# A change to a kernel

A Trainium2 kernel in raw Bass. Each change is traced through the code before it is run; then its result is given, and at the end why.

## The inputs

From the reference program:

~~~python
D_MODEL = 1024
BATCH = 1
SEQ = 256
DEPTH = 1
CHUNK = 64
MIX_WIDTH = D_MODEL
POOL_WIDTH = D_MODEL // 2
POOL_GROUPS = 4
POOL_GROUP_DIM = POOL_WIDTH // POOL_GROUPS
POOL_WINDOWS = (2, 4, 8, 16)
GDN_WIDTH = MIX_WIDTH - POOL_WIDTH
GDN_HEADS = 4
GDN_HEAD_DIM = GDN_WIDTH // GDN_HEADS
CONV_WIDTH = 4
D_FF = 4 * D_MODEL
EPS = 1e-6
IN_WIDTH = POOL_WIDTH + 4 * GDN_WIDTH + 2 * GDN_HEADS
DEPTH_2 = 2
N_MIXERS = 2
N_LAYERS_A = (DEPTH_2 + 1) // 2
N_LAYERS_B = DEPTH_2 // 2
SGU_BLOCK = 128
SGU_WIDTH = 2 * D_MODEL
SGU_GROUPS = 16
SGU_GROUP_DIM = SGU_WIDTH // SGU_GROUPS
RWKV_HEAD_DIM = 64
RWKV_HEADS = D_MODEL // RWKV_HEAD_DIM
DECAY_LORA = 64
AAA_LORA = 64
MV_LORA = 32
GATE_LORA = 128
FFN_HIDDEN = 4 * D_MODEL
RMS_EPS = 1e-6
LN_EPS = 1e-5
GN_EPS = 64e-5
_drawn_inputs = setup_inputs
def setup_inputs(seed=0):
    out = dict(first_inputs(seed))
    for name, value in second_inputs(seed + 1).items():
        if name != "x":
            out[name + "_2"] = value
    return out
def setup_inputs(seed=0):
    import zlib
    import numpy as np
    out = dict(_drawn_inputs(seed))
    spreads = {}
    factors = {'norm_mix': 2.822,
     'gdn_norm': 6.502,
     'norm_mlp': 3.088,
     'sgu_b_in_2': 4.931,
     'sgu_ln_g_2': 3.876,
     'sgu_ln_b_2': 8.0,
     'rwkv_w_lora_a_2': 8.0,
     'rwkv_w_lora_b_2': 8.0,
     'rwkv_a0_2': 5.141,
     'rwkv_ln_g_2': 5.074,
     'rwkv_ln_b_2': 8.0}
    for name, (base, spread) in spreads.items():
        noise = np.random.default_rng([zlib.crc32(name.encode()), seed]).standard_normal(out[name].shape)
        drawn = base * np.exp(spread * noise) if base else spread * noise
        out[name] = __import__('jax').numpy.asarray(drawn.astype(out[name].dtype))
    for name, factor in factors.items():
        out[name] = (out[name] * factor).astype(out[name].dtype)
    return out
~~~

## The kernel

This version passes the check below. Parts that the changes do not touch are left out, as marked.

~~~python
from contextlib import ExitStack
import concourse.bass as bass
import numpy as np
from concourse import mybir
F32 = mybir.dt.float32
F32R = mybir.dt.float32r
ALU = mybir.AluOpType
ACT = mybir.ActivationFunctionType
AX_X = mybir.AxisListType.X
P = 128
T = 256
D = 1024
KT = D // P
CH = T // P
EPS = 1e-6
FF = 4 * D
FCH = FF // 512
# ... lines 18 to 25 left out
UNIT = 2048
RING = 4
# ... lines 28 to 30 left out
U_SGU = U_FFN1 + 4 * FCH
U_SGO = U_SGU + 16
U_FFN2 = U_SGO + 8
U_LORA = U_FFN2 + 4 * FCH
# ... lines 35 to 77 left out
    def add(self, instruction):
        instruction.then_inc(self.semaphore, 1)
        self.n += 1
        return self.n
    def settle(self, n=None):
        self.engine.wait_ge(self.semaphore, self.n if n is None else n)
# ... lines 84 to 86 left out
def build_on(ctx, nc, dram, out, last_phase):
    def sb(name, shape, dtype=F32):
        return ctx.enter_context(nc.sbuf_tensor("sb_" + name, shape, dtype))
    def sem(name):
        return ctx.enter_context(nc.semaphore(name))
    PHASES = ["mixer", "ffn1", "sgu", "ffn2", "rwkv", "end"]
    on = {p: PHASES.index(p) <= PHASES.index(last_phase) for p in PHASES}
    n_units = {"mixer": U_FFN1, "ffn1": U_SGU, "sgu": U_FFN2, "ffn2": U_LORA, "rwkv": U_FFN3,
               "end": U_END}[last_phase]
    raw = [sb(f"raw{s}", [P, UNIT]) for s in range(RING)]
    whi = [sb(f"w_high{s}", [P, UNIT], F32R) for s in range(RING)]
    wlo = [sb(f"w_low{s}", [P, UNIT], F32R) for s in range(RING)]
    low_at = nc.sbuf_base - RING * UNIT * 4
    over_low = [nc.alloc_sbuf_tensor_at(f"sb_over_low{s}", [P, UNIT], F32, offset=low_at + 4 * UNIT * s)
                for s in range(RING)]
    x = sb("x", [P, KT, T])
    vec = sb("vectors", [P, NV])
    cm = sb("constants", [P, NCM])
    shared = sb("shared", [P, 3 * UNIT])
# ... lines 106 to 113 stand in the diff
    over_hid = place("over_hidden", 2 * UNIT, [P, UNIT])
    ARENA = 16896
    arena = sb("arena", [P, ARENA])
    arena_at = nc.sbuf_base - 4 * ARENA
    def in_arena(name, start, shape, dtype):
        return nc.alloc_sbuf_tensor_at("sb_" + name, shape, dtype, offset=arena_at + 4 * start)
    banks = ctx.enter_context(nc.psum_tensor("banks", [P, 4096], F32))
    bank = [banks[:, 512 * b:512 * b + 512] for b in range(8)]
    def carve(start, *shape):
        n = int(np.prod(shape))
        assert start + n <= ARENA, (start, n, ARENA)
        v = arena[:, start:start + n]
        if len(shape) == 2:
            v = v.rearrange("p (a b) -> p a b", b=shape[1])
        elif len(shape) == 3:
            v = v.rearrange("p (a b c) -> p a b c", b=shape[1], c=shape[2])
        return v
# ... lines 131 to 141 left out
    two = lambda ap: ap.rearrange("p (a b) -> p a b", a=2)
    def over(ap, n):
        return ap.rearrange("p (a b) -> p a b", a=1).broadcast_to([P, n, ap.shape[1]])
# ... lines 145 to 147 left out
    lo_done = sem("unit_low")
    w_used = sem("unit_used")
# ... lines 150 to 167 left out
    ss_done = sem("square_sums")
    r_done = sem("scales")
    x_done, x_tile = sem("residual"), sem("residual_last_but_one")
# ... lines 171 to 182 left out
    z_done = sem("gate_z")
    lt_ready = sem("l_transposed")
# ... lines 185 to 191 stand in the diff
    wo_done = sem("mixer_outputs_used")
    stored = sem("stored")
# ... lines 194 to 202 left out
    MX.sq = carve(10328, KT, T)
# ... lines 204 to 210 left out
    MX.Kd, MX.S = carve(14424, 4, P), carve(14936, 4, P)
    MX.qg = sb("keys_by_token", [P, 4, P])
    MX.rB = carve(15460, T)
# ... lines 214 to 218 left out
    MX.D = over_hid[:, 1024:2048]
# ... lines 220 to 233 left out
    FFN_U = [U_FFN1, U_FFN2, U_FFN3]
    IN_COLS = [4, 5, 2, 3, 0, 1, 6, 7, 8, 9]
# ... lines 236 to 243 stand in the diff
    SG = Buffers()
    SG.V = carve(0, CH, SGU_E)
    SG.U = carve(4096, GT, T)
    SG.sq = [carve(4096, KT, T), carve(6144, KT, T)]
    SG.ws = carve(8192, GT, P)
    SG.bv = carve(10240, SGU_E)
    SG.T = carve(12288, GT, P)
    SG.r = [carve(14336 + T * i, T) for i in range(2)]
    SG.ss = [carve(14848 + T * i, T) for i in range(2)]
    SG.g, SG.rc = sb("gating_norms", [P, KT]), sb("gating_scales", [P, CH])
    SG.y = [carve(14848 + 512 * i, 2, T) for i in range(2)]
    SG.stats = carve(15872, CH, 4, 6)
    SG.mv = carve(15920, CH, 2)
# ... lines 257 to 263 stand in the diff
    mask_done, rs_ps, norm_done = sem("spatial_masked"), sem("spatial_row_sums"), sem("normalised")
    g_done, x_folded, rc_ps, u_raw = (sem(n) for n in (
        "gating_norms", "gating_squares_folded", "gating_scales_in_psum", "u_in"))
    FFN_A = [A_FFN1, A_FFN2, A_FFN3]
    FFN_X = [X_MIX, X_SGU, X_RWKV]
    FFN_XO = [X_FFN1, X_FFN2, X_FFN3]
# ... lines 270 to 277 stand in the diff
    la_hi = [in_arena(f"lora_high{i}", 2056 + 4096 * i, [P, KT, 2 * P], F32R) for i in range(2)]
    la_lo = [in_arena(f"lora_low{i}", 4104 + 4096 * i, [P, KT, 2 * P], F32R) for i in range(2)]
    h_hi2, h_lo2 = (in_arena("mixer_input_" + n, o, [P, KT, T + 2], F32R) for n, o in (("high", 14368), ("low", 12296)))
    RW = Buffers()
    RW.H = carve(0, KT, T + 1)
    RW.V = carve(0, KT, T)
    RW.XS = carve(2056, KT, T)
    RW.XK = carve(10248, KT, T)
    RW.w0, RW.lb = over_hid[:, 0:D], over_hid[:, D:2 * D]
    RW.g_lb = carve(5128, D)
# ... lines 288 to 294 stand in the diff
    RW.R = carve(12296, KT, T)
    RW.PC = carve(14344, KT, CH, P + 1)
    RW.HG = carve(16408, T)
    RW.a = over_hid[:, :].rearrange("p (a b) -> p a b", b=T)
    RW.la_raw = arena[:, 12288:14336]
    RW.la_sc = [carve(4104 + 4096 * i, KT, 2 * P) for i in range(2)]
    RW.omm, RW.omka, RW.kk1k = carve(16664, 48), carve(16712, 8), carve(16720, 8)
    RW.pz, RW.stats, RW.mv, RW.rs = (carve(16728, 8), carve(16736, 8, 6), carve(16784, 8, 2), carve(16800, 8, 1))
    second = lambda s, h: raw[s][:, 1024 * h:1024 * h + 1024].rearrange("p (a b) -> p a b", b=P)
    small = lambda o, n: over_act[:, o:o + 8 * n].rearrange("p (a b) -> p a b", b=n)
    RW.W5, RW.X5, RW.L5 = small(0, 32), small(256, 32), small(512, 32)
    RW.W6, RW.X6, RW.L6 = small(1024, 64), small(1536, 64), small(2048, 64)
    later = lambda s, h: over_low[s][:, 1024 * h:1024 * h + 1024].rearrange("p (a b) -> p a b", b=P)
    RW.AK = [carve(14344, 8, P), later(0, 0), carve(14344, 8, P), second(3, 1)]
    RW.RK = [carve(7176, 8, P), later(1, 1), carve(7176, 8, P), second(3, 0)]
    RW.RB = [later(3, 0), later(0, 1), second(2, 0), carve(4104, 8, P)]
    RW.WTs = [small(2560, P), later(1, 0), small(2560, P), second(2, 1)]
    RW.YN = [small(3584, RN), small(3584, RN), carve(6152, 8, RN), carve(6664, 8, RN)]
    RW.RHS, RW.SA = carve(15368, 8, RN), carve(15880, 8, RN)
    RW.BON = over_act[:, 3584:4096].rearrange("p (a b) -> p a b", b=T)
    RW.tok, RW.Z = MX.qg, sb("state", [P, 2, P])
# ... lines 316 to 318 left out
    RW.DB, RW.LB, RW.WB = blocks(arena[:, 4104:5128]), blocks(arena[:, 6152:7176]), blocks(arena[:, 7176:8200])
    RW.WTB, RW.WWB = RW.DB, RW.LB
    RW.rB = RW.Z[:].rearrange("p a b -> p (a b)")
    RW.part = RW.Z[:].rearrange("p a b -> p (a b)")
    RW.KF = [RW.tok[:].rearrange("p a b -> p (a b)").rearrange("p (a b) -> p a b", b=T), carve(4104, 2, T),
             carve(4104 + 2 * T, 2, T)]
    RW.vtok = RW.XS.rearrange("p a b -> p (a b)").rearrange("p (m n) -> p m n", m=CH)
# ... lines 326 to 331 left out
    la_scaled, la_hi_done, la_lo_done = sem("lora_scaled"), sem("lora_high"), sem("lora_low")
# ... lines 333 to 368 left out
    def _(sp):
        def load(u, s, srcs, i=None, i_step=0):
            if i is None:
                if u >= RING:
                    sp.wait_ge(lo_done, u - RING + 1)
            else:
                sp.wait_ge(lo_done, i * i_step + (u - RING + 1))
            for dst, src in srcs:
                sp.dma_start(dst, src).then_inc(landed[s], 16)
        def inner(u, view, c):
            s = u % RING
            load(u, s, [(raw[s][:, :].rearrange("p (k n) -> p k n", k=KT), view[:, :, c * 256:c * 256 + 256])])
        def outer(u, view, k):
            s = u % RING
            load(u, s, [(two(raw[s][:, :]), view[:, k:k + 2, :])])
        def mlp(j, after_loop=lambda: None):
            up, down = ffn_v[j]
            u0 = FFN_U[j]
            if j == 2:
                sp.wait_ge(tail_ps, ps_at(3, "SA1"))
            inner(u0, up, 0)
            if j == 2:
                sp.wait_ge(tail_ps, ps_at(3, "Y"))
# ... lines 392 to 414 stand in the diff
                             (SG.T[:].rearrange("p a b -> p (a b)"), every(dram["sgu_b_s_2"].rearrange("a g i -> a (g i)")))):
                sp.dma_start(dst, src).then_inc(sgu_in, 16)
        def load_lora_first():
            sp.wait_ge(x_done, X_SGU + 4)
            v = RW.la_raw.rearrange("p (k n) -> p k n", k=KT)
            for dst, name in ((v[:, :, 0:64], "rwkv_w_lora_a_2"), (v[:, :, 64:P], "rwkv_a_lora_a_2"),
                              (v[:, :, P:2 * P], "rwkv_g_lora_a_2")):
                sp.dma_start(dst, by_k(dram[name][0])).then_inc(la_in, 16)
# ... lines 423 to 425 left out
        for j, c in enumerate(IN_COLS):
# ... lines 427 to 432 left out
            if j == 2:
                sp.dma_start(cm[:], dram["constants"]).then_inc(cm_in, 16)
# ... lines 435 to 476 left out
        chain = Chain(pool, pool_chain)
# ... lines 478 to 521 left out
    def _(act):
        chain = Chain(act, act_chain)
        def high(u, i=None):
            s = u % RING
            if type(i) is int:
                u, i = u + 4 * i, None
            if i is None:
                act.wait_ge(landed[s], landed_value(u))
                if u >= RING:
                    act.wait_ge(w_used, u - RING + 1)
            else:
                act.wait_ge(landed[s], i * 16 + landed_value(u))
                act.wait_ge(w_used, i * 4 + (u - RING + 1))
            nc.scalar.activation(whi[s][:], raw[s][:], ACT.Copy).then_inc(hi_done, 1)
        def rsqrt_of_sums(dst, ps, n, eps=EPS):
# ... lines 537 to 551 left out
        def x_squares(h):
            hs = slice(4 * h, 4 * h + 4)
# ... lines 554 to 597 left out
        chain.add(nc.scalar.activation(s[5], s[1], ACT.Exp, scale=-1.0))
        chain.add(nc.scalar.activation(s[4][:, 0, :], vcol("a_log", 0, 4), ACT.Exp))
        chain.settle()
        chain.add(nc.scalar.activation(s[2], s[2], ACT.Exp, scale=-1.0))
# ... lines 602 to 691 left out
        def mlp(j):
            u0, xd, h0 = FFN_U[j], FFN_X[j], FFN_H[j]
            for k in range(KT):
                act.wait_ge(x_done, xd + k // 2 + 1)
# ... lines 696 to 700 left out
                elif k in (0, 4):
                    act.wait_ge(wo_done, k // 4 + 1)
                elif k == 6:
                    act.wait_ge(w_used, u0)
                nc.scalar.activation(act_hi[:, k, :], x[:, k, :], ACT.Copy, scale=vcol(FFN_G[j], k)).then_inc(a_hi, 1)
            if j == 2:
                high(u0 + 1)
# ... lines 708 to 756 stand in the diff
            act.wait_ge(g_done, 1)
            for k in range(KT):
                act.wait_ge(x_done, X_FFN1 + k // 2 + 1)
                nc.scalar.activation(act_hi[:, k, :], x[:, k, :], ACT.Copy, scale=SG.g[:, k:k + 1]).then_inc(a_hi, 1)
            nc.scalar.activation(SG.sq[0][:], x[:], ACT.Square).then_inc(sq_done, 1)
            high(U_SGU + 2)
            for k in range(KT):
                last = nc.scalar.activation(SG.sq[1][:, k, :], x[:, k, :], ACT.Square, scale=vcol("norm_final", k))
            last.then_inc(sq_done, 1)
            high(U_SGU + 3)
            act.wait_ge(ss_done, SS["sgu"] + 1)
            rsqrt_of_sums(SG.r[0], bank[6][:, 0:T], D).then_inc(r_done, 1)
            act.wait_ge(norm_done, 1)
            rsqrt_of_sums(SG.r[1], SG.r[1], D).then_inc(r_done, 1)
# ... lines 771 to 803 left out
        if on["rwkv"]:
# ... lines 805 to 836 left out
            def key_scales(c):
                act.wait_ge(kn_ps, c + 1)
                ks = RW.a[:, 2 * c:2 * c + 2, :]
# ... lines 840 to 1026 left out
        if on["end"]:
            mlp(2)
# ... lines 1029 to 1035 stand in the diff
            act.wait_ge(ss_done, SS["final"] + 1)
            rsqrt_of_sums(FB.r2[2], bank[6][:, 0:T], D).then_inc(r_done, 1)
    @block.vector
    def _(dve):
        chain = Chain(dve, dve_chain)
        def low(u, i=None):
            s = u % RING
            dve.wait_ge(hi_done, u + 1 if i is None else i * 4 + (u + 1))
            nc.vector.tensor_tensor(wlo[s][:], raw[s][:], f32(whi[s][:]), ALU.subtract).then_inc(lo_done, 1)
# ... lines 1045 to 1248 left out
        for m in range(CH):
            dve.wait_ge(prod_ps, 3 + m)
            at = MX.AT[:, 4 * m:4 * m + 4, :]
# ... lines 1252 to 1285 left out
        def residual(c, bk, done, count):
            dve.wait_ge(done, count + c + 1)
            xs = x[:, 2 * c:2 * c + 2, :]
            nc.vector.tensor_tensor(xs, xs, two(bank[bk][:]), ALU.add).then_inc(x_done, 1)
# ... lines 1290 to 1298 left out
        def halved(sq, dst):
            for n in (4, 2):
                chain.add(nc.vector.tensor_tensor(sq[:, 0:n, :], sq[:, 0:n, :], sq[:, n:2 * n, :], ALU.add))
                chain.settle()
            return nc.vector.tensor_tensor(dst, sq[:, 0, :], sq[:, 1, :], ALU.add)
        def gating_low(c):
            for k in (2 * c, 2 * c + 1):
                dve.wait_ge(x_done, X_FFN1 + c + 1)
                dve.wait_ge(a_hi, A_SGU + k + 1)
# ... lines 1308 to 1317 stand in the diff
                nc.vector.scalar_tensor_tensor(h_lo2[:, k, 1:T + 1], x[:, k, :], vcol("norm_mix_g1", k),
                                               f32(h_hi2[:, k, 1:T + 1]), ALU.mult, ALU.subtract).then_inc(a_lo, 1)
        def mlp(j, after_sum=lambda c: None):
            u0, h0 = FFN_U[j], FFN_H[j]
            low(u0 + 2)
# ... lines 1323 to 1389 stand in the diff
                chain.add(nc.vector.tensor_scalar(RW.omka, vcol("k_a", 0, 8), -1.0, 1.0, ALU.mult, ALU.add))
                chain.add(nc.vector.tensor_scalar(RW.kk1k, vcol("k_k", 0, 8), 1024.0, None, ALU.mult))
                chain.settle()
                dve.wait_ge(la_in, 48)
            v = RW.la_raw.rearrange("p (k n) -> p k n", k=KT)
            for m, a, b in ((3, 0, 64), (4, 64, P), (5, P, 2 * P)):
                mu = (RW.omm[:, 8 * m:8 * m + 8], vcol("mu", 8 * m, 8))[n].rearrange("p (k n) -> p k n", n=1)
                last = nc.vector.tensor_tensor(RW.la_sc[n][:, :, a:b], v[:, :, a:b], mu.broadcast_to([P, KT, b - a]),
                                               ALU.mult)
            last.then_inc(la_scaled, 1)
        def accumulated(a0, c, u_end):
            if c < 3:
                dve.wait_ge(acc_ps, a0 + c + 1)
# ... lines 1403 to 1411 stand in the diff
                halved(SG.sq[v], SG.ss[v]).then_inc(x_folded, 1)
# ... lines 1413 to 1416 left out
            dve.wait_ge(r_done, RD["sgu"] + 1)
            dve.wait_ge(ss_done, SS["sgu"] + 2)
            chain.add(nc.vector.tensor_tensor(r2, r1, r1, ALU.mult))
            chain.settle()
            nc.vector.tensor_tensor(r2, r2, bank[7][:, 0:T], ALU.mult).then_inc(norm_done, 1)
            dve.wait_ge(r_done, RD["sgu"] + 2)
            nc.vector.tensor_tensor(r2, r2, r1, ALU.mult).then_inc(norm_done, 1)
# ... lines 1424 to 1439 left out
            for g in range(4):
# ... lines 1441 to 1447 left out
                cs = slice(g * 512, g * 512 + 512)
# ... lines 1449 to 1511 left out
            for c in range(4):
                accumulated(ACC_SGU, c, U_FFN2)
                xs = x[:, 2 * c:2 * c + 2, :]
                nc.vector.tensor_tensor(xs, xs, two(bank[2 + c][:]), ALU.add).then_inc(x_done, 1)
                if c and on["ffn2"]:
                    mlp_low(1, c - 1)
# ... lines 1518 to 1526 stand in the diff
            def mix(q, k, xs):
                mu = vcol("mu", 8 * MIXES[3 + q] + k)
                dve.wait_ge(xs_part, 8 * q + k + 1)
                nc.vector.scalar_tensor_tensor(xs[:, k, :], RW.H[:, k, 0:T], mu, xs[:, k, :], ALU.mult,
                                               ALU.add).then_inc(xs_done, 1)
            def mixed_low(q, k, xs):
# ... lines 1533 to 1555 left out
            def keys(c):
                cs = slice(2 * c, 2 * c + 2)
# ... lines 1558 to 1582 left out
            def bonus(q):
# ... lines 1584 to 1586 left out
                nc.vector.tensor_tensor(v, v, two(BONUS_BANK(q)[:]), ALU.mult).then_inc(bon_done, 1)
            for k in range(KT):
                nc.vector.scalar_tensor_tensor(RW.H[:, k, 1:T + 1], x[:, k, :], vcol("norm_mix_g1", k), RW.rB,
# ... lines 1590 to 1594 left out
                mixed_low(0, k, RW.XK)
# ... lines 1596 to 1603 stand in the diff
                nc.vector.tensor_tensor(dst[:, 1:T], dst[:, 1:T], RW.prev[i][:, 1:T], ALU.add).then_inc(la_mixed, 1)
            low(U_RKV + 3)
            dve.wait_ge(lora_in, 48)
            for n in range(4):
                dve.wait_ge(yw_ps, n + 1)
                cs = slice((n % 2) * 512, (n % 2) * 512 + 512)
                nc.vector.tensor_tensor(RW.LD[:, n // 2, cs], bank[2 + n][:], RW.w0[:, cs], ALU.add).then_inc(yw_sum, 1)
# ... lines 1611 to 1707 left out
            def gate(p):
                dve.wait_ge(yt_ps, p + 1)
                cs = slice(2 * p, 2 * p + 2)
# ... lines 1711 to 1793 left out
        if on["end"]:
# ... lines 1795 to 1800 left out
            for a, b in OUT_TILES:
                xs = x[:, a:b, :]
                nc.vector.tensor_tensor(xs, xs, over(FB.r2[2], b - a), ALU.mult).then_inc(x_done, 1)
    @block.tensor
    def _(pe):
        def split_matmul(dst, l_hi, l_lo, r_hi, r_lo, start, stop, **kw):
            nc.tensor.matmul(dst, l_lo, r_hi, start=start, stop=False, **kw)
            nc.tensor.matmul(dst, l_hi, r_lo, start=False, stop=False, **kw)
            return nc.tensor.matmul(dst, l_hi, r_hi, start=False, stop=stop, **kw)
        def project(u, b, a0=None):
# ... lines 1811 to 1813 left out
            for t in range(2):
                for k in range(KT):
                    if t == 0 and a0 is not None:
                        pe.wait_ge(a_lo, a0 + k + 1)
                    cs = slice(t * P, t * P + P)
# ... lines 1819 to 1822 left out
        def quarter(u, b, n):
# ... lines 1824 to 1828 left out
            cs = slice(t * P, t * P + P)
# ... lines 1830 to 1834 left out
        def project_by_tile(u, b, tile_used, a0=None):
# ... lines 1836 to 1838 left out
            for k in range(KT):
                for t in range(2):
                    cs = slice(t * P, t * P + P)
                    ins = split_matmul(bank[b][:, t * T:t * T + T], h[:, k, cs], l[:, k, cs], act_hi[:, k, :],
                                       act_lo[:, k, :], start=k == 0 and t == 0, stop=k == KT - 1,
                                       skip_group_check=True)
                ins.then_inc(tile_used if k < KT - 1 else w_used, 1)
        def project_low_last(u, b, a0):
            s = u % RING
            h, l = (w[s][:, :].rearrange("p (k n) -> p k n", k=KT) for w in (whi, wlo))
            parts = [(k, slice(t * P, t * P + P), bank[b][:, t * T:t * T + T], t) for t in range(2) for k in range(KT)]
            pe.wait_ge(lo_done, u + 1)
            for k, cs, dst, t in parts:
                pe.wait_ge(a_hi, a0 + k + 1)
                nc.tensor.matmul(dst, l[:, k, cs], act_hi[:, k, :], start=k == 0 and t == 0, stop=False,
                                 skip_group_check=True)
# ... lines 1855 to 1872 left out
        def first(j):
            h, l = (w[j][:, :].rearrange("p (k n) -> p k n", k=KT) for w in (whi, wlo))
            for t in range(2):
                cs = slice(t * P, t * P + P)
# ... lines 1877 to 2084 left out
        def mixed_out(c, ks, done=None):
# ... lines 2086 to 2088 left out
            for k in ks:
                pe.wait_ge(a_lo, A_OUT + k + 1)
                for t in range(2):
                    cs = slice(t * P, t * P + P)
# ... lines 2093 to 2099 left out
        for c in range(4):
            mixed_out(c, range(4))
            if c < 2:
# ... lines 2103 to 2106 left out
                last.then_inc(ss_done, 1)
        for c in range(4):
            mixed_out(c, range(4, KT))
        def accumulate(u, s, i=None, first=False, last=False):
            q = u % RING
            h, l = two(whi[q][:, :]), two(wlo[q][:, :])
            pe.wait_ge(lo_done, u + 1 if i is None else i * 4 + (u + 1))
            for n in range(KT):
                cs = slice(n * P, n * P + P)
                dst = bank[2 + n // 2][:, (n % 2) * T:(n % 2) * T + T]
                for k in range(2):
                    ins = split_matmul(dst, h[:, k, cs], l[:, k, cs], hid_hi[:, 2 * s + k, :], hid_lo[:, 2 * s + k, :],
                                       start=first and k == 0 and n % 2 == 0, stop=last and k == 1,
                                       skip_group_check=True)
                if last and n % 2 and n < KT - 1:
                    ins.then_inc(acc_ps, 1)
# ... lines 2123 to 2159 stand in the diff
            def row_sums(q):
                if q >= 2:
# ... lines 2162 to 2166 left out
            def square_sum(v):
                pe.wait_ge(x_folded, v + 1)
                nc.tensor.matmul(bank[6 + v][:, 0:T], ones, SG.ss[v], start=True, stop=True).then_inc(ss_done, 1)
# ... lines 2170 to 2223 left out
            for q in range(8):
                pe.wait_ge(h_lo, H_SGU + q + 1)
# ... lines 2226 to 2230 left out
        if on["rwkv"]:
            def input_sums(c):
                pe.wait_ge(sq_done, SQ["rwkv"] + c + 1)
                for k in (2 * c, 2 * c + 1):
                    ins = nc.tensor.matmul(bank[6][:, 0:T], ones, RW.sq[:, k, :], start=k == 0, stop=k == KT - 1)
                return ins
            def small_products(k):
# ... lines 2238 to 2246 stand in the diff
            input_sums(1)
            pe.wait_ge(la_lo_done, 2)
            pe.wait_ge(h_edge, 1)
            pe.wait_ge(x_done, X_FFN2 + 2)
            small_products(0)
            input_sums(2)
            input_sums(3).then_inc(ss_done, 1)
# ... lines 2254 to 2640 left out
~~~

## The check

Each version is built for the chip and then run in the instruction-level simulator with its race detector on. The run must end, and the outputs must be finite and agree with the reference within bounds. A version can fail by a data race, a semaphore race, a deadlock, NaN or inf, wrong values, a read of memory that it has not written, or a refusal by the build. The simulator fills memory that was never written with NaN and refuses most reads of bytes that still belong to an earlier tile.

## Change 1, to the kernel above

~~~diff
--- before.py
+++ after.py
@@ -106,8 +106,8 @@
     at = nc.sbuf_base - 3 * UNIT * 4
     def place(name, offset, shape, dtype=F32):
         return nc.alloc_sbuf_tensor_at("sb_" + name, shape, dtype, offset=at + 4 * offset)
-    act_hi = place("act_high", 0, [P, KT, T], F32R)
-    act_lo = place("act_low", UNIT, [P, KT, T], F32R)
+    act_parts = place("act_parts", 0, [P, 2, KT, T], F32R)
+    act_hi, act_lo = act_parts[:, 0], act_parts[:, 1]
     hid_hi = place("hidden_high", 2 * UNIT, [P, 4, T], F32R)
     hid_lo = place("hidden_low", 2 * UNIT + 4 * T, [P, 4, T], F32R)
     over_act = place("over_act", 0, [P, 2 * UNIT])
@@ -185,7 +185,9 @@
     inv_lt, inv_x_ps, inv_x, inv_d_ps = (sem(n) for n in (
         "inv_level", "inv_x_psum", "inv_x", "inv_d_psum"))
     inv_wt, inv_t_ps, inv_w = sem("inv_wt"), sem("inv_t_psum"), sem("inv_w")
-    up_ps, relu_done, h_hi, h_lo = sem("up_in_psum"), sem("relu"), sem("hidden_hi"), sem("hidden_lo")
+    h_hi, h_lo = sem("hidden_hi"), sem("hidden_lo")
+    half_copied, unit_taken, x_added = sem("half_copied"), sem("ffn_unit_taken"), sem("ffn_part_added")
+    last_tile = sem("ffn_last_tile_in_psum")
     acc_ps = sem("accumulated")
     out_used = sem("output_activation_used")
     sq_folded = sem("squares_folded")
@@ -236,8 +238,21 @@
     CONV_UNITS = [0, 1, 2, 3, 6, 7]
     OUT_BANKS = [4, 5, 2, 3]
     FB = Buffers()
-    FB.r, FB.h = carve(0, 4, T), carve(1024, 4, T)
+    FB.r, FB.h = carve(0, 2, T), carve(512, 2, T)
     FB.sq = carve(2048, KT, T)
+    slot_pair = place("hidden_slots_01", 2 * UNIT, [P, 2, 2, 2, T], F32R)
+    slot_arena = in_arena("hidden_slot_2", 1024, [P, 2, 2, T], F32R)
+    slot_own = sb("hidden_slot_3", [P, 2, 2, T], F32R)
+    FB.slots = [slot_pair[:, 0], slot_pair[:, 1], slot_arena[:], slot_own[:]]
+    FFN_ORDER = []
+    for _q in range(4):
+        FFN_ORDER += [("up", i) for i in range(4 * _q, 4 * _q + 4)]
+        FFN_ORDER += [("down", _q, n) for n in range(4)]
+    FFN_BANK = lambda m: 2 * (m % 3)
+    up_before = lambda m: sum(o[0] == "up" for o in FFN_ORDER[:m])
+    down_before = lambda m: sum(o[0] == "down" for o in FFN_ORDER[:m])
+    halves_at = lambda b: banks[:, 512 * b:512 * b + 1024].rearrange("p (t h n) -> p t h n", t=2, h=2)
+    tiles_at = lambda b: banks[:, 512 * b:512 * b + 1024].rearrange("p (t n) -> p t n", t=2)[:, :, 0:T]
     FB_AT = [14336, 10248, 14336]
     FB.r2, FB.ss = [carve(o, T) for o in FB_AT], [carve(o + T, T) for o in FB_AT]
     FB.t = [[carve(o + 512 + 512 * i, 2, T) for i in range(2)] for o in FB_AT]
@@ -257,7 +272,7 @@
     SG.rs = carve(15924, CH, 1)
     sgu_in = sem("gating_parameters_in")
     every = lambda row: row.broadcast_to([P, row.shape[1]])
-    r_sq = sem("relu_squared")
+    h_sq = sem("hidden_squared")
     v_raw, v_act, v_stat, u_act, vn_done = (sem(n) for n in (
         "v_in", "v_activated", "v_statistics", "u_activated", "v_normalised"))
     y_done, sp_ps, t_done = sem("gated"), sem("spatial_in_psum"), sem("spatial_shift")
@@ -270,8 +285,7 @@
     FFN_G = ["norm_mlp", "norm_ffn_g0", "norm_ffn_g1"]
     FFN_H = [0, 24, 40]
     H_SGU = 16
-    FFN_ACC = [0, 6, 9]
-    ACC_SGU = 3
+    ACC_SGU = 0
     SS = {"mixer": 0, "ffn1": 7, "sgu": 8, "ffn2": 10, "rwkv": 11, "ffn3": 12, "final": 13}
     SQ = {"mixer": 0, "ffn1": 7, "sgu": 8, "ffn2": 10, "rwkv": 11, "ffn3": 15, "final": 16}
     RD = {"sgu": 7, "rwkv": 9, "final": 10}
@@ -288,7 +302,7 @@
     RW.IP = carve(6152, KT, CH, P)
     RW.HW = carve(6152, T)
     RW.K = carve(8200, KT, T)
-    RW.sq = carve(0, KT, T)
+    RW.sq = over_act[:, 0:UNIT].rearrange("p (a b) -> p a b", b=T)
     RW.prev = [carve(4104 + T * i, T) for i in range(2)]
     RW.A = carve(10248, KT, T)
     RW.LD = carve(12296, CH, D)
@@ -392,23 +406,17 @@
             inner(u0 + 1, up, 1)
             if j == 2:
                 sp.wait_ge(tail_ps, ps_at(3, "Y"))
-            def chunk(i):
-                for q in range(4):
-                    u = u0 + 2 + q
-                    s = u % RING
-                    if q < 2:
-                        load(u, s, [(raw[s][:, :].rearrange("p (k n) -> p k n", k=KT),
-                                     up[:, :, bass.ds(i * 512 + (512 + q * 256), 256)])], i, 4)
-                    else:
-                        load(u, s, [(two(raw[s][:, :]), down[:, bass.ds(i * 4 + (q - 2) * 2, 2), :])], i, 4)
-            if j == 1 and on["rwkv"]:
-                chunk(0)
-                load_lora_first()
-            with sp.Fori(1 if j == 1 and on["rwkv"] else 0, FCH - 1) as i:
-                chunk(i)
-            after_loop()
-            outer(u0 + 4 * FCH - 2, down, 4 * FCH - 4)
-            outer(u0 + 4 * FCH - 1, down, 4 * FCH - 2)
+            for m in range(2, len(FFN_ORDER)):
+                if m == 6 and j == 1 and on["rwkv"]:
+                    load_lora_first()
+                if m == len(FFN_ORDER) - 2:
+                    after_loop()
+                kind, *at = FFN_ORDER[m]
+                if kind == "up":
+                    inner(u0 + m, up, at[0])
+                else:
+                    q, n = at
+                    inner(u0 + m, down[:, 8 * q:8 * q + 8, :], n)
         def load_sgu():
             sp.wait_ge(x_done, X_MIX + 4)
             for dst, src in ((SG.ws[:], dram["w_s_t"]), (SG.bv[:], every(dram["sgu_b_in_2"][0:1, SGU_E:])),
@@ -708,49 +716,33 @@
             high(u0 + 2)
             nc.scalar.activation(FB.sq[:], x[:], ACT.Square).then_inc(sq_done, 1)
             high(u0 + 3)
-            def relu(i, s):
-                act.wait_ge(w_used, i * 4 + (u0 - 2 + s + 1))
-                act.wait_ge(h_lo, i * 2 + (h0 - 2 + s + 1))
-                nc.scalar.activation(FB.r[:, 2 * s:2 * s + 2, :], two(bank[s][:]), ACT.Relu).then_inc(relu_done, 1)
-            def square(i, s):
-                act.wait_ge(relu_done, i * 2 + (16 * j + s + 1))
-                if not (type(i) is int and i == 0):
-                    act.wait_ge(w_used, i * 4 + (u0 + s + 1))
-                nc.scalar.activation(hid_hi[:, 2 * s:2 * s + 2, :], FB.r[:, 2 * s:2 * s + 2, :], ACT.Square)\
-                    .then_inc(h_hi, 1)
-            for s in range(2):
-                act.wait_ge(w_used, u0 + s + 1)
-                nc.scalar.activation(FB.r[:, 2 * s:2 * s + 2, :], two(bank[s][:]), ACT.Relu).then_inc(relu_done, 1)
-            high(u0 + 4)
-            high(u0 + 5)
-            def body(i, last=False):
-                for s in range(2):
-                    square(i, s)
-                high(u0 + 6, i)
-                high(u0 + 7, i)
-                for s in range(2):
-                    relu(i + 1, s)
-                if not last:
-                    high(u0 + 8, i)
-                    high(u0 + 9, i)
-            def body_end(s):
-                square(FCH - 1, s)
-                if u0 + 4 * FCH < n_units:
-                    high(u0 + 4 * FCH + s)
-            body(0)
-            if j == 1 and on["rwkv"]:
-                for i in range(1, FCH - 2):
-                    body(i)
-                    if i in (2, 3):
-                        n = i - 2
-                        act.wait_ge(la_scaled, n + 1)
-                        nc.scalar.activation(la_hi[n][:], RW.la_sc[n], ACT.Copy).then_inc(la_hi_done, 1)
-            else:
-                with act.Fori(1, FCH - 2) as i:
-                    body(i)
-            body(FCH - 2, last=True)
-            for s in range(2):
-                body_end(s)
+            def copy_half(m):
+                act.wait_ge(w_used, u0 + m + 1)
+                if FFN_ORDER[m][0] == "up":
+                    act.wait_ge(h_sq, 16 * j + up_before(m))
+                    dst = FB.r
+                else:
+                    d = down_before(m)
+                    if d == 14:
+                        act.wait_ge(x_done, FFN_XO[j] + 1)
+                    elif d >= 2:
+                        act.wait_ge(x_added, 12 * j + min(d - 1, 12))
+                    dst = FB.t[j][d % 2]
+                nc.scalar.activation(dst, halves_at(FFN_BANK(m))[:, :, 1, :], ACT.Copy).then_inc(half_copied, 1)
+            def hidden_high(m):
+                i = FFN_ORDER[m][1]
+                act.wait_ge(h_sq, 16 * j + i + 1)
+                nc.scalar.activation(FB.slots[i % 4][:, 0], FB.h, ACT.Copy).then_inc(h_hi, 1)
+            for m in range(len(FFN_ORDER) - 1):
+                copy_half(m)
+                if m + 4 < len(FFN_ORDER) or (m + 4 < len(FFN_ORDER) + 2 and u0 + m + 4 < n_units):
+                    high(u0 + m + 4)
+                if FFN_ORDER[m][0] == "up":
+                    hidden_high(m)
+                if j == 1 and on["rwkv"] and m in (14, 18):
+                    n = (m - 14) // 4
+                    act.wait_ge(la_scaled, n + 1)
+                    nc.scalar.activation(la_hi[n][:], RW.la_sc[n], ACT.Copy).then_inc(la_hi_done, 1)
         if on["ffn1"]:
             mlp(0)
         if on["sgu"]:
@@ -1029,7 +1021,7 @@
             for c in range(3):
                 act.wait_ge(x_done, X_FFN3 + c + 1)
                 nc.scalar.activation(FB.sq[:, 2 * c:2 * c + 2, :], x[:, 2 * c:2 * c + 2, :], ACT.Square).then_inc(sq_done, 1)
-            act.wait_ge(x_tile, 1)
+            act.wait_ge(x_tile, 3)
             nc.scalar.activation(FB.sq[:, 6, :], x[:, 6, :], ACT.Square).then_inc(sq_done, 1)
             act.wait_ge(x_done, X_FFN3 + 4)
             nc.scalar.activation(FB.sq[:, 7, :], x[:, 7, :], ACT.Square).then_inc(sq_done, 1)
@@ -1308,10 +1300,9 @@
                 nc.vector.scalar_tensor_tensor(act_lo[:, k, :], x[:, k, :], SG.g[:, k:k + 1], f32(act_hi[:, k, :]),
                                                ALU.mult, ALU.subtract).then_inc(a_lo, 1)
         def mixer_low(c):
-            if c < 0:
+            if c == 0:
                 nc.vector.memset(f32(h_hi2[:, :, 0:1]), 0.0)
                 nc.vector.memset(f32(h_lo2[:, :, 0:1]), 0.0).then_inc(h_edge, 1)
-                return
             for k in (2 * c, 2 * c + 1):
                 dve.wait_ge(x_done, X_FFN2 + c + 1)
                 dve.wait_ge(a_hi, A_RWKV + k + 1)
@@ -1323,67 +1314,68 @@
             low(u0 + 3)
             dve.wait_ge(sq_done, SQ[("ffn1", "ffn2", "ffn3")[j]] + 1)
             halved(FB.sq, FB.ss[j]).then_inc(sq_folded, 1)
-            low(u0 + 4)
-            low(u0 + 5)
-            def hidden(i, then=lambda s: None):
-                for s in range(2):
-                    hs = slice(2 * s, 2 * s + 2)
-                    dve.wait_ge(relu_done, i * 2 + (16 * j + s + 1))
-                    nc.vector.tensor_tensor(FB.h[:, hs, :], FB.r[:, hs, :], FB.r[:, hs, :], ALU.mult).then_inc(r_sq, 1)
-                for s in range(2):
-                    hs = slice(2 * s, 2 * s + 2)
-                    dve.wait_ge(h_hi, i * 2 + (h0 + s + 1))
-                    dve.wait_ge(r_sq, i * 2 + (16 * j + s + 1))
-                    nc.vector.tensor_tensor(hid_lo[:, hs, :], FB.h[:, hs, :], f32(hid_hi[:, hs, :]), ALU.subtract)\
-                        .then_inc(h_lo, 1)
-                    then(s)
-            def body(i, last):
-                hidden(i)
-                low(u0 + 6, i)
-                low(u0 + 7, i)
-                if not last:
-                    low(u0 + 8, i)
-                    low(u0 + 9, i)
-            if j == 1 and on["rwkv"]:
-                for i in range(FCH - 2):
-                    body(i, False)
-                    if i in (1, 2):
-                        scale_lora(i - 1)
-                    elif i in (3, 4):
-                        n = i - 3
+            def token_scale():
+                dve.wait_ge(ss_done, SS[("ffn1", "ffn2", "ffn3")[j]] + 1)
+                chain.add(nc.vector.tensor_scalar(FB.r2[j], bank[6][:, 0:T], 1.0 / D, EPS, ALU.mult, ALU.add))
+                chain.settle()
+                chain.add(nc.vector.reciprocal(FB.r2[j], FB.r2[j]))
+            def add_half(m, t):
+                dve.wait_ge(half_copied, 31 * j + m + 1)
+                nc.vector.tensor_tensor(t, t, halves_at(FFN_BANK(m))[:, :, 0, :], ALU.add).then_inc(unit_taken, 1)
+                dve.wait_ge(unit_taken, 31 * j + m + 1)
+            def up_taken(m):
+                add_half(m, FB.r)
+                nc.vector.scalar_tensor_tensor(FB.h, FB.r, 0.0, FB.r, ALU.max, ALU.mult).then_inc(h_sq, 1)
+            def hidden_low(m):
+                i = FFN_ORDER[m][1]
+                slot = FB.slots[i % 4]
+                dve.wait_ge(h_hi, h0 + i + 1)
+                nc.vector.tensor_tensor(slot[:, 1], FB.h, f32(slot[:, 0]), ALU.subtract).then_inc(h_lo, 1)
+            def down_taken(m):
+                q, n = FFN_ORDER[m][1:]
+                t = FB.t[j][down_before(m) % 2]
+                add_half(m, t)
+                chain.add(nc.vector.tensor_tensor(t, t, over(FB.r2[j], 2), ALU.mult))
+                if q:
+                    dve.wait_ge(x_added, 12 * j + 4 * (q - 1) + n + 1)
+                chain.settle()
+                xs = x[:, 2 * n:2 * n + 2, :]
+                nc.vector.tensor_tensor(xs, xs, t, ALU.add).then_inc(x_done if q == 3 else x_added, 1)
+            for m in range(len(FFN_ORDER) - 1):
+                if FFN_ORDER[m][0] == "up":
+                    up_taken(m)
+                else:
+                    down_taken(m)
+                u = u0 + m + 3
+                if m and (m + 3 < len(FFN_ORDER) or (m + 3 < len(FFN_ORDER) + 2 and u < n_units)):
+                    low(u)
+                if FFN_ORDER[m][0] == "up":
+                    hidden_low(m)
+                if m == 3:
+                    token_scale()
+                if j == 1 and on["rwkv"]:
+                    if m in (8, 12):
+                        scale_lora((m - 8) // 4)
+                    elif m in (16, 20):
+                        n = (m - 16) // 4
                         dve.wait_ge(la_hi_done, n + 1)
                         nc.vector.tensor_tensor(la_lo[n][:], RW.la_sc[n], f32(la_hi[n][:]), ALU.subtract)\
                             .then_inc(la_lo_done, 1)
-            else:
-                with dve.Fori(0, FCH - 2) as i:
-                    body(i, False)
-            dve.wait_ge(ss_done, SS[("ffn1", "ffn2", "ffn3")[j]] + 1)
-            chain.add(nc.vector.tensor_scalar(FB.r2[j], bank[6][:, 0:T], 1.0 / D, EPS, ALU.mult, ALU.add))
-            chain.settle()
-            chain.add(nc.vector.reciprocal(FB.r2[j], FB.r2[j]))
-            body(FCH - 2, True)
-            hidden(FCH - 1, lambda s: low(u0 + 4 * FCH + s) if u0 + 4 * FCH < n_units else None)
-            chain.settle()
-            for c in range(4 if j < 2 else 3):
-                accumulated(FFN_ACC[j], c, u0 + 4 * FCH)
-                t = FB.t[j][c % 2]
-                if c >= 2:
-                    dve.wait_ge(x_done, FFN_XO[j] + c - 1)
-                chain.add(nc.vector.tensor_tensor(t, two(bank[2 + c][:]), over(FB.r2[j], 2), ALU.mult))
+            for c in range(3):
+                after_sum(c)
+            t, b = FB.t[j][1], FFN_BANK(len(FFN_ORDER) - 1)
+            dve.wait_ge(x_added, 12 * j + 12)
+            dve.wait_ge(x_done, FFN_XO[j] + 2)
+            for i in range(2):
+                if i:
+                    dve.wait_ge(w_used, u0 + len(FFN_ORDER))
+                else:
+                    dve.wait_ge(last_tile, j + 1)
+                chain.add(nc.vector.tensor_tensor(t[:, i, :], tiles_at(b)[:, i, :], FB.r2[j], ALU.mult))
                 chain.settle()
-                xs = x[:, 2 * c:2 * c + 2, :]
-                nc.vector.tensor_tensor(xs, xs, t, ALU.add).then_inc(x_done, 1)
-                after_sum(c)
-            if j == 2:
-                accumulated(FFN_ACC[j], 3, u0 + 4 * FCH)
-                t = FB.t[j][1]
-                dve.wait_ge(x_done, FFN_XO[j] + 2)
-                for i in range(2):
-                    chain.add(nc.vector.tensor_tensor(t[:, i, :], two(bank[5][:])[:, i, :], FB.r2[j], ALU.mult))
-                for i in range(2):
-                    chain.settle(chain.n - 1 + i)
-                    nc.vector.tensor_tensor(x[:, 6 + i, :], x[:, 6 + i, :], t[:, i, :], ALU.add)\
-                        .then_inc(x_done if i else x_tile, 1)
+                nc.vector.tensor_tensor(x[:, 6 + i, :], x[:, 6 + i, :], t[:, i, :], ALU.add)\
+                    .then_inc(x_done if i else x_tile, 1)
+            after_sum(3)
         def scale_lora(n):
             if n == 0:
                 chain.add(nc.vector.tensor_scalar(RW.omm, vcol("mu", 0, 48), -1.0, 1.0, ALU.mult, ALU.add))
@@ -1403,9 +1395,8 @@
             else:
                 dve.wait_ge(w_used, u_end)
         if on["ffn1"]:
-            mlp(0, lambda c: gating_low(c - 1) if c and on["sgu"] else None)
+            mlp(0, lambda c: gating_low(c) if on["sgu"] else None)
         if on["sgu"]:
-            gating_low(3)
             r1, r2 = SG.r
             def fold(v):
                 dve.wait_ge(sq_done, SQ["sgu"] + v + 1)
@@ -1518,9 +1509,8 @@
             if on["ffn2"]:
                 mlp_low(1, 3)
         if on["ffn2"]:
-            mlp(1, lambda c: mixer_low(c - 1) if on["rwkv"] else None)
+            mlp(1, lambda c: mixer_low(c) if on["rwkv"] else None)
         if on["rwkv"]:
-            mixer_low(3)
             dve.wait_ge(r_done, RD["rwkv"] + 1)
             chain.add(nc.vector.memset(RW.H[:, :, 0:1], 0.0))
             by_chunk = lambda t: t.rearrange("p a (m b) -> p a m b", m=CH)
@@ -1596,8 +1586,8 @@
             low(U_RKV + 2)
             dve.wait_ge(lora_ps, 1)
             for i, dst in enumerate((RW.HW, RW.HG)):
-                chain.add(nc.vector.tensor_tensor(dst, bank[2 + i][:, 0:T], RW.rB, ALU.mult))
-                chain.add(nc.vector.tensor_tensor(RW.prev[i][:, 1:T], bank[2 + i][:, T + 1:2 * T], RW.rB[:, 0:T - 1],
+                chain.add(nc.vector.tensor_tensor(dst, bank[4 + i][:, 0:T], RW.rB, ALU.mult))
+                chain.add(nc.vector.tensor_tensor(RW.prev[i][:, 1:T], bank[4 + i][:, T + 1:2 * T], RW.rB[:, 0:T - 1],
                                                   ALU.mult))
             for i, dst in enumerate((RW.HW, RW.HG)):
                 chain.settle(chain.n if i else chain.n - 2)
@@ -2123,37 +2113,62 @@
             ins.then_inc(w_used, 1)
         def mlp(j):
             u0, h0, a0 = FFN_U[j], FFN_H[j], FFN_A[j]
-            def up(u, s, i=None, first=False):
-                q = u % RING
-                h, l = (w[q][:, :].rearrange("p (k n) -> p k n", k=KT) for w in (whi, wlo))
-                pe.wait_ge(lo_done, u + 1 if i is None else i * 4 + (u + 1))
-                if i is not None:
-                    pe.wait_ge(relu_done, i * 2 + (16 * j + s + 1))
+            def wide(dst, l_hi, l_lo, parts, start, stop):
+                nc.tensor.matmul(two(dst), l_hi, parts, start=start, stop=False, skip_group_check=True)
+                return nc.tensor.matmul(dst[:, T:2 * T], l_lo, parts[:, 0, :], start=False, stop=stop,
+                                        skip_group_check=True)
+            def begin(m):
+                q = (u0 + m) % RING
+                pe.wait_ge(lo_done, u0 + m + 1)
+                if m >= 3:
+                    pe.wait_ge(unit_taken, 31 * j + m - 2)
+                return (w[q][:, :].rearrange("p (k n) -> p k n", k=KT) for w in (whi, wlo))
+            def up(m):
+                h, l = begin(m)
                 for t in range(2):
                     for k in range(KT):
-                        if first and t == 0 and s == 0:
+                        if m == 0 and t == 0:
                             pe.wait_ge(a_lo, a0 + k + 1)
                         cs = slice(t * P, t * P + P)
-                        ins = split_matmul(bank[s][:, t * T:t * T + T], h[:, k, cs], l[:, k, cs], act_hi[:, k, :],
-                                           act_lo[:, k, :], start=k == 0, stop=k == KT - 1)
+                        ins = wide(bank[FFN_BANK(m) + t], h[:, k, cs], l[:, k, cs], act_parts[:, :, k, :],
+                                   start=k == 0, stop=k == KT - 1)
                 ins.then_inc(w_used, 1)
-            def body(i, first=False):
-                for s in range(2):
-                    up(u0 + 2 + s, s, i)
-                if first:
+            def hidden_of(q, k):
+                return FB.slots[k // 2][:, :, k % 2, :]
+            def down(m, ks=range(KT)):
+                q = FFN_ORDER[m][1]
+                h, l = begin(m)
+                pe.wait_ge(h_lo, h0 + 4 * q + ks[-1] // 2 + 1)
+                for t in range(2):
+                    for k in ks:
+                        cs = slice(t * P, t * P + P)
+                        ins = wide(bank[FFN_BANK(m) + t], h[:, k, cs], l[:, k, cs], hidden_of(q, k),
+                                   start=k == 0, stop=k == KT - 1)
+                if ks[-1] == KT - 1:
+                    ins.then_inc(w_used, 1)
+            def down_last(m):
+                h, l = begin(m)
+                for t in range(2):
+                    for k in range(KT):
+                        cs, parts = slice(t * P, t * P + P), hidden_of(3, k)
+                        ins = split_matmul(bank[FFN_BANK(m) + t][:, 0:T], h[:, k, cs], l[:, k, cs], parts[:, 0, :],
+                                           parts[:, 1, :], start=k == 0, stop=k == KT - 1)
+                    ins.then_inc(w_used if t else last_tile, 1)
+            for m0 in range(0, len(FFN_ORDER), 8):
+                for m in range(m0, m0 + 4):
+                    up(m)
+                if m0 == 0:
                     pe.wait_ge(sq_folded, j + 1)
                     nc.tensor.matmul(bank[6][:, 0:T], ones, FB.ss[j], start=True, stop=True).then_inc(ss_done, 1)
-                for s in range(2):
-                    pe.wait_ge(h_lo, i * 2 + (h0 + s + 1))
-                    accumulate(u0 + 4 + s, s, i, first=first and s == 0)
-            up(u0, 0, first=True)
-            up(u0 + 1, 1)
-            body(0, first=True)
-            with pe.Fori(1, FCH - 1) as i:
-                body(i)
-            for s in range(2):
-                pe.wait_ge(h_lo, h0 + 2 * FCH - 2 + s + 1)
-                accumulate(u0 + 4 * FCH - 2 + s, s, last=s == 1)
+                down(m0 + 4, range(6))
+                down(m0 + 5, range(6))
+                down(m0 + 4, range(6, KT))
+                down(m0 + 5, range(6, KT))
+                down(m0 + 6)
+                if m0 + 7 < len(FFN_ORDER) - 1:
+                    down(m0 + 7)
+                else:
+                    down_last(m0 + 7)
         if on["ffn1"]:
             mlp(0)
         if on["sgu"]:
@@ -2238,9 +2253,9 @@
                 pe.wait_ge(a_lo, A_RWKV + k + 1)
                 for b in range(2):
                     ns = slice(b * P, b * P + P)
-                    split_matmul(bank[2 + b][:, 0:T], la_hi[0][:, k, ns], la_lo[0][:, k, ns], h_hi2[:, k, 1:T + 1],
+                    split_matmul(bank[4 + b][:, 0:T], la_hi[0][:, k, ns], la_lo[0][:, k, ns], h_hi2[:, k, 1:T + 1],
                                  h_lo2[:, k, 1:T + 1], start=k == 0, stop=k == KT - 1, skip_group_check=True)
-                    ins = split_matmul(bank[2 + b][:, T:2 * T], la_hi[1][:, k, ns], la_lo[1][:, k, ns], h_hi2[:, k, 0:T],
+                    ins = split_matmul(bank[4 + b][:, T:2 * T], la_hi[1][:, k, ns], la_lo[1][:, k, ns], h_hi2[:, k, 0:T],
                                        h_lo2[:, k, 0:T], start=False, stop=k == KT - 1, skip_group_check=True)
                 return ins
             input_sums(0)
~~~

### Trace

1. Hunks in order.
 - `act_parts` [P,2,KT,T] replaces the two act tensors.
 - `relu_done` and `up_ps` go; `half_copied`, `unit_taken`, `x_added`, `last_tile` come.
 - FB.r and FB.h shrink. Four hidden slots, `FFN_ORDER`, `FFN_BANK` and two PSUM views are added.
 - `h_sq` replaces `r_sq`; ACC_SGU becomes 0.
 - RW.sq moves to over_act.
 - SP loads `down` by columns. ACT, DVE and PE mlp bodies are rewritten.
 - x_tile wait is 3. mixer_low and gating_low call sites move.
 - The lora sums move from banks 2,3 to 4,5.

2. Placement. `act_parts` covers floats 0..4096 of shared, the bytes of the former pair. `slot_pair` is 2·2·2·256 = 2048 floats at 4096..6144, inside 3·UNIT. `slot_arena` is 1024..2048, after FB.r 0..512 and FB.h 512..1024, before FB.sq at 2048 and la_hi[0] at 2056. `slot_own` adds 4096 bytes. NV, NCM and other allocations are left out, so no SBUF total can be formed.

3. Arithmetic. For up, `matmul(two(dst), l_hi, parts)` gives hi·hi in columns 0..255 and hi·lo in 256..511. The second matmul adds lo·hi to the upper half. The start clears the bank's bits at k=0, and that same matmul writes all 512 columns, so the rest accumulate. The lower half never gets stop. The Trainium skill says last_mm has no observable effect, and the matmuls pass skip_group_check. Halves sum to the three products of the former split. `(r max 0)*r` is relu squared.

4. Indices. Up i yields hidden chunks 2i and 2i+1 in slot i%4. Down q loads `down[:, 8*q:8*q+8, :]`, and `hidden_of(q,k)` reads slot k//2, part k%2. At q=0,k=5: slot 2, chunk 5. At q=3,k=7: slot 3, chunk 31. Output n covers x tiles 2n and 2n+1. They agree.

5. Bank reuse. Units 0,1,2 use banks 0-1, 2-3, 4-5. `begin(m)` waits `31*j+m-2`: m=3 needs unit 0 taken, m=16 needs unit 13, m=31 needs unit 28, whose banks are 2,3. The loops cover 31 units, so the base 31j is right. DVE's add follows `half_copied`, hence ACT and DVE do not read one bank together. Could units 1 and 2 at mlp start meet old readers? Unit 0 waits all eight a_lo values, produced after every residual read of banks 2..5. For unit 31, bank 2 is read after `last_tile` while PE writes bank 3.

6. FB.r and FB.h reuse. ACT's copy at an up waits `h_sq 16j+up_before(m)`, so at m=8 it waits for four squares. DVE overwrites FB.h only after hidden_low, which waited for ACT's h_hi. Slot 0 is rewritten at m=8 after w_used for unit 8. PE issues units 4..7 earlier, and the skill's TensorE page has matmuls complete in program order. This is ordered.

7. t buffers. Down d uses t[d%2]. At d=2 the wait is x_added 1, at d=12 it is 11, at d=13 it is 12. At d=14 the previous user is d=12 at m=28, which increments x_done, and the code waits XO+1. The final d=15 waits x_done XO+2. Every value names use d-2. x_added rises 12 per mlp; x_done rises 3+1=4. x_tile rises once per mlp, so 3 is the third.

8. Does `down_taken(4)` read FB.r2 before the reciprocal lands? There is no settle after it. But add_half issues a later VectorE add and waits for its unit_taken; VectorE is a strict FIFO with no overlap past its drain, and the reciprocal precedes that add. Closed by `dve.wait_ge(unit_taken, 31*j+m+1)`. The in-place product then waits chain.settle before x is changed.

9. May x change at q=0? ACT's squares of x are waited through sq_done, and act_lo was produced on DVE earlier. Nothing in this FFN needs the unchanged x later.

10. Progress. ACT order is copy_half(m), high(u0+m+4), hidden_high(m); DVE is take(m), low(u0+m+3), hidden_low(m). PE's down(5, range(6)) needs lo of unit 5 (DVE m=2), unit 2 taken and three h_lo. It does not need unit 4 taken. down(4, range(6,KT)) needs the fourth h_lo, which follows low(u0+6) at m=3, fed by high(u0+6) at ACT m=2. SP for u0+6 needs lo of u0+2. down(6) needs low at m=3; up(8) needs low at m=5 and unit 5 taken. Unit 31 needs low at m=28. Units u0+32 and u0+33 are raised at ACT m=28,29 and lowered at DVE m=29,30, the former pair. No cycle appears.

11. h counters: 16 per mlp plus 8 for SGU match [0,24,40] and H_SGU=16. acc_ps now rises only in SGU, three times from 0, which matches ACC_SGU=0.

12. Lora. The DMA is queued before unit 6; scaling is at DVE m=8,12, high copies at ACT m=14,18, low at DVE m=16,20. Each wait points to an earlier position. la_hi[0] overwrites FB.sq after the folding that PE awaited before unit 4. FB.t[1] at 10760..11784 stays clear of la_lo[1], which ends at 10248, and la_raw at 12288.

13. After-loop calls. gating_low(0..2) and mixer_low(0..2) need ACT values resting on x_done up to +3, all issued in the loop. The fourth follows the final add. The edge memset falls on la_raw bytes whose DVE reads are past.

14. RW.sq in act_hi bytes: the last PE reader is up 27, and x_done X_FFN2+1 comes after unit 28. The rewrite of act_hi waits for scales formed from those sums. RW.H at 0..2056 is cleared after r_done, hence after down_last read slot 2.

15. Lora banks 4,5: unit 29 used them, and PE waits `x_done X_FFN2+2`, its last reader. Banks 2,3 belong to unit 31, finished earlier on PE but read until x_done+4; small_products no longer touches them. Whether the left-out key projections write 4,5 before DVE reads the lora sums cannot be seen. The yw products use banks 2..5 and depend on la_mixed.

16. No fault is found in the printed lines. The riskiest new access is PE's lora write to banks 4,5 against the DVE reads of unit 29, closed by `pe.wait_ge(x_done, X_FFN2 + 2)`. What stays open is unseen: the space total and bank use after line 2254. The forecast is a pass.

Verdict before the run: it passes the check (chance of passing: 79 in 100).

### Result

The version passed the check. It also gave the right result on a Trainium2 chip.

## Why change 1 passed

A near version failed with a data race:

~~~text
RaceCondition: Single-core race (core 0)
WRITE(sb_mixer_input_high_66) without proper synchronization with prior op READ(sb_hidden_slots_at_14336_61) which is PE instruction #3988, but this WRITE is only synchronized with PE instructions through #3978.
Prior Instruction I-8706 :  PE Matmult out=[dt.float32@banks_set+1024:[[4096, 128], [1, 256]]] in=[dt.float32r@sb_hidden_slots_at_14336_61_set+256:[[2048, 128], [1, 256]], dt.float32r@sb_w_low1_set+768:[[2048, 128], [1, 128]]] start_tensor_calc=False stop_tensor_calc=False tile_size=(128, 128) tile_position=(0, 0) 
[cut]
~~~

From that version to this one (the hunks that bear on the fault; 4 others are left out):

~~~diff
--- before.py
+++ after.py
@@ -241,14 +241,12 @@
     FB.r, FB.h = carve(0, 2, T), carve(512, 2, T)
     FB.sq = carve(2048, KT, T)
-    SLOTS = 5
-    slot_pair = place("hidden_slots_0", 2 * UNIT, [P, 2, 2, 2, T], F32R)
-    slot_one = in_arena("hidden_slot_2", 1024, [P, 2, 2, T], F32R)
-    slots_far = {o: in_arena(f"hidden_slots_at_{o}", o, [P, 2, 2, 2, T], F32R) for o in (4096, 14336)}
-    FB.slots = [[slot_pair[:, 0], slot_pair[:, 1], slot_one[:], slots_far[o][:, 0], slots_far[o][:, 1]]
-                for o in (4096, 14336, 4096)]
-    FFN_ORDER = [("up", i) for i in range(5)]
+    slot_pair = place("hidden_slots_01", 2 * UNIT, [P, 2, 2, 2, T], F32R)
+    slot_arena = in_arena("hidden_slot_2", 1024, [P, 2, 2, T], F32R)
+    slot_own = sb("hidden_slot_3", [P, 2, 2, T], F32R)
+    FB.slots = [slot_pair[:, 0], slot_pair[:, 1], slot_arena[:], slot_own[:]]
+    FFN_ORDER = []
     for _q in range(4):
+        FFN_ORDER += [("up", i) for i in range(4 * _q, 4 * _q + 4)]
         FFN_ORDER += [("down", _q, n) for n in range(4)]
-        FFN_ORDER += [("up", i) for i in range(4 * _q + 5, min(4 * _q + 9, 16))]
     FFN_BANK = lambda m: 2 * (m % 3)
     up_before = lambda m: sum(o[0] == "up" for o in FFN_ORDER[:m])
@@ -735,5 +733,5 @@
                 i = FFN_ORDER[m][1]
                 act.wait_ge(h_sq, 16 * j + i + 1)
-                nc.scalar.activation(FB.slots[j][i % SLOTS][:, 0], FB.h, ACT.Copy).then_inc(h_hi, 1)
+                nc.scalar.activation(FB.slots[i % 4][:, 0], FB.h, ACT.Copy).then_inc(h_hi, 1)
             for m in range(len(FFN_ORDER) - 1):
                 copy_half(m)
@@ -1331,5 +1329,5 @@
             def hidden_low(m):
                 i = FFN_ORDER[m][1]
-                slot = FB.slots[j][i % SLOTS]
+                slot = FB.slots[i % 4]
                 dve.wait_ge(h_hi, h0 + i + 1)
                 nc.vector.tensor_tensor(slot[:, 1], FB.h, f32(slot[:, 0]), ALU.subtract).then_inc(h_lo, 1)
@@ -2137,5 +2135,5 @@
                 ins.then_inc(w_used, 1)
             def hidden_of(q, k):
-                return FB.slots[j][(4 * q + k // 2) % SLOTS][:, :, k % 2, :]
+                return FB.slots[k // 2][:, :, k % 2, :]
             def down(m, ks=range(KT)):
                 q = FFN_ORDER[m][1]
~~~

The rule comes from the message: a write must be ordered behind every earlier PE read of the same bytes. The change keeps hidden tiles in four slots, and `down_last` reads them late, while DVE and ACT already start the next phase.

`h_hi2` begins at arena float 14368 and spans 2064 floats, to 16432. The near version put two of its five slots, for j=1, at 14336 to 16384. Unit 31 read hidden tile 13 there, since 13 % 5 is 3. The message fits: output at `banks` +1024 is bank 2, which is FFN_BANK(31), and `w_low1` +768 is k=3, t=0. PE #3988 is the tenth matmul of `down_last`, so #3978 would be the last of unit 30. The mixer-input write had waited for unit 30 only. The writer is likely the edge memset or ACT's high copy; the message does not name its engine.

The printed line that removes this is `FB.slots = [slot_pair[:, 0], slot_pair[:, 1], slot_arena[:], slot_own[:]]`. None of these slots covers 14368 onward.

Two other late uses are also kept apart. `RW.sq` left arena 0 to 2048, where `slot_arena` at 1024 to 2048 is still read. The lora sums use banks 4 and 5 behind `pe.wait_ge(x_done, X_FFN2 + 2)`, not banks 2 and 3 of unit 31. Neither older form's own failure is shown.

The trace in hindsight. The forecast was right. Steps 14 and 15 closed the squares and the banks, but the pair of the near failure was not examined: step 2 placed the slots and never compared them with `h_hi2`.

Step 8, "no overlap past its drain", is false: the Trainium skill says the DRAIN is not a data-visibility fence. The wait on a later VectorE add's `unit_taken` is what closes it.

Step 13, "The edge memset falls on la_raw bytes", is false for the high half: `la_raw` ends at 14336 and `h_hi2` starts at 14368. Only the low edge, from 12296, lies in `la_raw`.

Step 14's rewrite of `act_hi` and step 15's later use of banks 4 and 5 rested on left-out lines; the result settles both, and the SBUF total.

To carry over. When a ring of buffers is laid over an arena, compare each slot's float range with every tile that the next phase writes before the last matmul has read its slot, edge memsets included.
